# A change to a kernel

A Trainium2 kernel in Tile for eight cores. Each change is traced through the code before it is run; then its result is given, and at the end why.

## The reference

~~~python
import math
import jax
import jax.numpy as jnp
from jax import lax
import numpy as np
D_MODEL = 4096
BATCH = 1
SEQ = 256
DEPTH = 1
HEAD_DIM = 128
N_SB_HEADS = 16
N_DIL_HEADS = 16
SB_WIDTH = N_SB_HEADS * HEAD_DIM
DIL_WIDTH = N_DIL_HEADS * HEAD_DIM
MIX_WIDTH = SB_WIDTH + DIL_WIDTH
SPLIT_SIZES = (SB_WIDTH, SB_WIDTH, SB_WIDTH, SB_WIDTH, DIL_WIDTH, DIL_WIDTH, DIL_WIDTH, DIL_WIDTH)
IN_COLS = sum(SPLIT_SIZES)
SPLIT_POINTS = tuple(sum(SPLIT_SIZES[:i + 1]) for i in range(len(SPLIT_SIZES) - 1))
Q_BLOCK = 128
DIL_PAIRS = ((128, 1), (512, 4), (2048, 16))
ALIBI_MAX_BIAS = 8.0
EPS = 1e-6
kernel_name = 'hybrid_stickbreak_dilated_block'
def rmsnorm(x, g):
    xf = x.astype(jnp.float32)
    y = xf * lax.rsqrt(jnp.mean(xf * xf, axis=-1, keepdims=True) + EPS)
    return (y * g.astype(jnp.float32)).astype(x.dtype)
def split_heads(t, n_heads):
    b, s, _ = t.shape
    return t.reshape(b, s, n_heads, HEAD_DIM).transpose(0, 2, 1, 3)
def head_rmsnorm_merge(y, g):
    b, h, s, d = y.shape
    yf = y.astype(jnp.float32)
    yf = yf * lax.rsqrt(jnp.mean(yf * yf, axis=-1, keepdims=True) + EPS)
    return yf.transpose(0, 2, 1, 3).reshape(b, s, h * d) * g.astype(jnp.float32)
def alibi_slopes(n_heads):
    return jnp.exp2(-ALIBI_MAX_BIAS * jnp.arange(1, n_heads + 1, dtype=jnp.float32) / n_heads)
def stick_breaking_attention(q, k, v):
    b, h, s, d = q.shape
    nb = s // Q_BLOCK
    inv_sqrt_d = 1.0 / math.sqrt(d)
    kf = k.astype(jnp.float32)
    vf = v.astype(jnp.float32)
    qb = q.astype(jnp.float32).reshape(b, h, nb, Q_BLOCK, d).transpose(2, 0, 1, 3, 4)
    k_pos = jnp.arange(s)
    def one_block(args):
        qi, blk = args
        z = jnp.einsum('bhqd,bhkd->bhqk', qi, kf) * inv_sqrt_d
        q_pos = blk * Q_BLOCK + jnp.arange(Q_BLOCK)
        mask = k_pos[None, :] < q_pos[:, None]
        log_beta = jax.nn.log_sigmoid(z)
        log_one_minus = jnp.where(mask, jax.nn.log_sigmoid(-z), 0.0)
        suffix = lax.cumsum(log_one_minus, axis=3, reverse=True) - log_one_minus
        a = jnp.where(mask, jnp.exp(log_beta + suffix), 0.0)
        return jnp.einsum('bhqk,bhkd->bhqd', a, vf)
    out = lax.map(one_block, (qb, jnp.arange(nb)))
    return out.transpose(1, 2, 0, 3, 4).reshape(b, h, s, d)
def dilated_branch(q, k, v, slopes, window, dilation):
    b, h, s, d = q.shape
    n = window // dilation
    L = s // dilation
    Lp = -(-L // n) * n
    nb = Lp // n
    inv_sqrt_d = 1.0 / math.sqrt(d)
    def to_local(t):
        t = t.astype(jnp.float32).reshape(b, h, L, dilation, d).transpose(0, 1, 3, 2, 4)
        t = jnp.pad(t, ((0, 0), (0, 0), (0, 0), (0, Lp - L), (0, 0)))
        return t.reshape(b, h, dilation, nb, n, d)
    def with_prev(t):
        prev = jnp.pad(t, ((0, 0), (0, 0), (0, 0), (1, 0), (0, 0), (0, 0)))[:, :, :, :-1]
        return jnp.concatenate([prev, t], axis=4)
    ql = to_local(q)
    kw = with_prev(to_local(k))
    vw = with_prev(to_local(v))
    qi = jnp.arange(n)[:, None]
    ki = jnp.arange(2 * n)[None, :] - n
    steps = qi - ki
    blk = jnp.arange(nb)[:, None, None]
    valid = (steps >= 0)[None] & (steps <= n)[None] & ((blk * n + ki[None]) >= 0)
    dist = (steps * dilation).astype(jnp.float32)
    sc = jnp.einsum('bhrnqd,bhrnkd->bhrnqk', ql, kw) * inv_sqrt_d
    sc = sc - slopes[None, :, None, None, None, None] * dist
    sc = jnp.where(valid, sc, -jnp.inf)
    m = jnp.max(sc, axis=-1, keepdims=True)
    p = jnp.exp(sc - m)
    den = jnp.sum(p, axis=-1, keepdims=True)
    num = jnp.einsum('bhrnqk,bhrnkd->bhrnqd', p, vw)
    def from_local(t):
        x_dim = t.shape[-1]
        t = t.reshape(b, h, dilation, Lp, x_dim)[:, :, :, :L]
        return t.transpose(0, 1, 3, 2, 4).reshape(b, h, s, x_dim)
    return from_local(num), from_local(den), from_local(m)
def dilated_attention(q, k, v):
    slopes = alibi_slopes(q.shape[1])
    parts = [dilated_branch(q, k, v, slopes, w, r) for (w, r) in DIL_PAIRS]
    m_all = parts[0][2]
    for part in parts[1:]:
        m_all = jnp.maximum(m_all, part[2])
    num = sum(pn * jnp.exp(pm - m_all) for (pn, _, pm) in parts)
    den = sum(pd * jnp.exp(pm - m_all) for (_, pd, pm) in parts)
    return num / den
def setup_float32(seed: int = 0) -> dict:
    key = jax.random.key(0)
    ks = jax.random.split(key, 10)
    x = jax.random.normal(ks[0], (BATCH, SEQ, D_MODEL), jnp.float32)
    c = jax.random.normal(ks[1], (BATCH, D_MODEL), jnp.float32)
    w_ada = jax.random.normal(ks[2], (DEPTH, D_MODEL, 3 * D_MODEL), jnp.float32) * D_MODEL ** -0.5
    b_ada = 0.01 * jax.random.normal(ks[3], (DEPTH, 3 * D_MODEL), jnp.float32)
    g_norm = 1.0 + 0.1 * jax.random.normal(ks[4], (DEPTH, D_MODEL), jnp.float32)
    w_in = jax.random.normal(ks[5], (DEPTH, D_MODEL, IN_COLS), jnp.float32) * D_MODEL ** -0.5
    g_sb = 1.0 + 0.1 * jax.random.normal(ks[6], (DEPTH, SB_WIDTH), jnp.float32)
    g_dil = 1.0 + 0.1 * jax.random.normal(ks[7], (DEPTH, DIL_WIDTH), jnp.float32)
    w_out = jax.random.normal(ks[8], (DEPTH, MIX_WIDTH, D_MODEL), jnp.float32) * MIX_WIDTH ** -0.5
    g_final = 1.0 + 0.1 * jax.random.normal(ks[9], (D_MODEL,), jnp.float32)
    return {'x': x, 'c': c, 'w_ada': w_ada, 'b_ada': b_ada, 'g_norm': g_norm,
            'w_in': w_in, 'g_sb': g_sb, 'g_dil': g_dil, 'w_out': w_out, 'g_final': g_final}
def reference_float32(x, c, w_ada, b_ada, g_norm, w_in, g_sb, g_dil, w_out, g_final):
    cs = jax.nn.silu(c.astype(jnp.float32))
    for layer in range(DEPTH):
        mod = cs @ w_ada[layer].astype(jnp.float32) + b_ada[layer].astype(jnp.float32)
        shift, scale, gate = jnp.split(mod, 3, axis=-1)
        h = rmsnorm(x, g_norm[layer]).astype(jnp.float32) * (1.0 + scale[:, None, :]) + shift[:, None, :]
        proj = jnp.einsum('bsd,de->bse', h.astype(x.dtype), w_in[layer])
        sb_q, sb_k, sb_v, sb_z, dl_q, dl_k, dl_v, dl_z = jnp.split(proj, SPLIT_POINTS, axis=-1)
        y_sb = stick_breaking_attention(split_heads(sb_q, N_SB_HEADS), split_heads(sb_k, N_SB_HEADS),
                                        split_heads(sb_v, N_SB_HEADS))
        y_sb = head_rmsnorm_merge(y_sb, g_sb[layer]) * jax.nn.silu(sb_z.astype(jnp.float32))
        y_dl = dilated_attention(split_heads(dl_q, N_DIL_HEADS), split_heads(dl_k, N_DIL_HEADS),
                                 split_heads(dl_v, N_DIL_HEADS))
        y_dl = head_rmsnorm_merge(y_dl, g_dil[layer]) * jax.nn.silu(dl_z.astype(jnp.float32))
        y = jnp.concatenate([y_sb, y_dl], axis=-1).astype(x.dtype)
        out = jnp.einsum('bse,ed->bsd', y, w_out[layer])
        x = x + (gate[:, None, :] * out.astype(jnp.float32)).astype(x.dtype)
    return rmsnorm(x, g_final)
_drawn_inputs = setup_float32
def setup_float32(seed=0):
    import zlib
    import numpy as np
    out = dict(_drawn_inputs(seed))
    spreads = {}
    factors = {'b_ada': 4.867}
    for name, (base, spread) in spreads.items():
        noise = np.random.default_rng([zlib.crc32(name.encode()), seed]).standard_normal(out[name].shape)
        drawn = base * np.exp(spread * noise) if base else spread * noise
        out[name] = jnp.asarray(drawn.astype(out[name].dtype))
    for name, factor in factors.items():
        out[name] = (out[name] * factor).astype(out[name].dtype)
    return out
def setup_inputs():
    return {k: jnp.asarray(v).astype(jnp.bfloat16) for k, v in setup_float32(0).items()}
def reference(**inputs):
    out = reference_float32(**{k: v.astype(jnp.float32) for k, v in inputs.items()})
    return jax.tree.map(lambda v: v.astype(jnp.bfloat16), out)
~~~

## The kernel

This version passes the check below.

~~~python
import math
import numpy as np
import concourse.bass as bass
from concourse import mybir
from concourse.libnrt import PhysicalAddress, get_dma_mask_from_physical, logical_to_physical_core_id
NCORES = 8
D = 4096
S = 256
KT = D // 128
EPS = 1e-6
F32 = mybir.dt.float32
BF16 = mybir.dt.bfloat16
AF = mybir.ActivationFunctionType
ALU = mybir.AluOpType
GROUP = [list(range(NCORES))]
AXES = ("core_a", "core_b", "hbm")
def input_shard_spec():
    return {
        "g_sb": (None, AXES),
        "g_dil": (None, AXES),
        "w_out": (None, None, AXES),
        "g_final": (AXES,),
    }
def _constants():
    import ml_dtypes
    i = np.arange(128)
    ident = np.eye(128)
    ntri = -(i[:, None] >= i[None, :]).astype(np.float64)
    nones = -np.ones((128, 128))
    mean = np.full((128, 128), 1.0 / 128)
    neg = np.where(i[:, None] >= i[None, :], -1e30, 0.0)
    return np.concatenate([ident, ntri, nones, mean, neg], axis=1).astype(ml_dtypes.bfloat16)
def _dilated_bias():
    slopes = 2.0 ** (-8.0 * np.arange(1, 17) / 16)
    q = np.arange(S)[:, None]
    k = np.arange(S)[None, :]
    dist = q - k
    mult = ((dist >= 0) & (dist <= 128)).astype(int)
    for r in (4, 16):
        mult = mult + ((dist >= 0) & (dist % r == 0))
    logm = np.where(mult > 0, np.log(np.maximum(mult, 1)), 0.0)
    out = np.zeros((NCORES, 128, 2, 384), np.float32)
    for h in range(16):
        b = np.where(mult > 0, -slopes[h] * dist + logm, -1e30)
        out[h // 2, :, h % 2, 0:128] = b[0:128, 0:128]
        out[h // 2, :, h % 2, 128:384] = b[128:256, :]
    return out.reshape(NCORES, 128, 768)
def kernel(tc, ins, outs):
    nc = tc.nc
    out = outs[0]
    x, c, w_ada, b_ada = ins["x"], ins["c"], ins["w_ada"], ins["b_ada"]
    g_norm, w_in, g_sb, g_dil = ins["g_norm"], ins["w_in"], ins["g_sb"], ins["g_dil"]
    w_out, g_final = ins["w_out"], ins["g_final"]
    const_d = nc.inline_tensor(_constants(), name="const_bf")
    bias_d = nc.inline_tensor(_dilated_bias(), name="dil_bias")
    with (
        tc.sbuf_pool(name="const", bufs=1) as cp,
        tc.sbuf_pool(name="wts", bufs=21) as wp,
        tc.sbuf_pool(name="work", bufs=2) as wk,
        tc.psum_pool(name="pj", bufs=3) as pj,
        tc.psum_pool(name="pa", bufs=2) as pa,
        tc.psum_pool(name="pm", bufs=3) as pm,
    ):
        nc.scalar.preload_act_table_set("natural_log_exp_and_others")
        xr = cp.tile([128, 2, D], BF16, name="xr")
        def load_x(eng, rt, lo):
            eng.dma_start(out=xr[:, rt, lo:lo + 2048], in_=x[0, rt * 128:(rt + 1) * 128, lo:lo + 2048])
        crow = cp.tile([32, 128], BF16, name="crow")
        nc.sync.dma_start(out=crow[:], in_=c[0, :].rearrange("(a b) -> a b", b=128))
        cst = cp.tile([128, 640], BF16, name="cst")
        nc.sync.dma_start(out=cst[:], in_=const_d[:, :])
        load_x(nc.scalar, 0, 0)
        load_x(nc.scalar, 0, 2048)
        load_x(nc.sync, 1, 0)
        load_x(nc.sync, 1, 2048)
        pid_s = nc.sync.partition_id()
        pid_g = nc.gpsimd.partition_id()
        ident, ntri = cst[:, 0:128], cst[:, 128:256]
        nones, mean, neg = cst[:, 256:384], cst[:, 384:512], cst[:, 512:640]
        vec = cp.tile([108, 128], BF16, name="vec")
        bias = cp.tile([128, 768], F32, name="bias")
        nc.gpsimd.dma_start(out=vec[0:64, :], in_=b_ada[0, 0:8192].rearrange("(a b) -> a b", b=128))
        nc.gpsimd.dma_start(out=vec[64:96, :], in_=g_norm[0, :].rearrange("(a b) -> a b", b=128))
        nc.gpsimd.dma_start(out=vec[96:98, :], in_=g_sb[0, :].rearrange("(a b) -> a b", b=128))
        nc.gpsimd.dma_start(out=vec[98:100, :], in_=g_dil[0, :].rearrange("(a b) -> a b", b=128))
        nc.gpsimd.dma_start(out=vec[104:108, :], in_=g_final[:].rearrange("(a b) -> a b", b=128))
        nc.gpsimd.dma_start(
            out=vec[100:104, :],
            in_=b_ada[0, bass.ds(pid_g * 512 + 8192, 512)].rearrange("(a b) -> a b", b=128),
        )
        def late_loads():
            nc.sync.dma_start(out=bias[:], in_=bias_d[bass.ds(pid_s, 1), :, :].rearrange("a p f -> (a p) f"))
        xs = cp.tile([128, 2, 512], BF16, name="xs")
        ones32 = cp.tile([128, 1], F32, name="ones32")
        nc.vector.memset(ones32[:], 1.0)
        ones_col = cp.tile([128, 1], BF16, name="ones_col")
        nc.vector.memset(ones_col[:], 1.0)
        eps = cp.tile([128, 1], F32, name="eps")
        nc.vector.memset(eps[:], EPS)
        warm = cp.tile([128, 1], F32, name="warm")
        nc.scalar.activation(out=warm[:], in_=eps[:], func=AF.Ln)
        stream = []
        def wload(src, name, pieces=1):
            t = wp.tile([128, 8 * 256], BF16, name=name, tag="w")
            w = t[:].rearrange("p (k f) -> p k f", f=src.shape[-1])
            n = src.shape[1] // pieces
            for i in range(0, src.shape[1], n):
                d = nc.sync.dma_start(out=w[:, i:i + n, :], in_=src[:, i:i + n, :])
                depth = 3 if pieces == 1 else 4
                if len(stream) >= depth:
                    tc.add_manual_dep(
                        d.ins, stream[-depth].ins.name,
                        mybir.DependencyInfo(mybir.DependencyClass.Sync, mybir.DependencyReason.DATA),
                        reason="bounded DMA queue",
                    )
                stream.append(d)
            return w
        mod_off = (pid_s >> 2) * (D - 1024) + pid_s * 256
        def load_mod(quarter, q4):
            return wload(
                w_ada[0, q4 * 1024:(q4 + 1) * 1024, bass.ds(mod_off + quarter * 1024, 256)].rearrange(
                    "(k p) f -> p k f", p=128
                ), f"ada{quarter}{q4}",
            )
        def load_gate(q8):
            return wload(
                w_ada[0, q8 * 512:(q8 + 1) * 512, bass.ds(pid_s * 512 + 2 * D, 512)].rearrange(
                    "(k p) f -> p k f", p=128
                ), f"gate{q8}", 2,
            )
        def load_in(group, q4, pieces=1):
            return wload(
                w_in[0, q4 * 1024:(q4 + 1) * 1024, bass.ds(pid_s * 256 + group * 2048, 256)].rearrange(
                    "(k p) f -> p k f", p=128
                ), f"win{group}{q4}", pieces,
            )
        def load_out(q8):
            return wload(
                w_out[0, q8 * 512:(q8 + 1) * 512, :].rearrange("(k p) f -> p k f", p=128), f"wout{q8}", 2,
            )
        order = tc.manual_schedule(engines={mybir.EngineType.PE, mybir.EngineType.Activation, mybir.EngineType.DVE, mybir.EngineType.Pool})
        order.__enter__()
        cs = cp.tile([128, 32], BF16, name="cs")
        csf = cp.tile([128, 32], F32, name="csf")
        ident32 = cp.tile([128, 128], F32, name="ident32")
        order_in = (1, 0, 2, 3, 5, 4, 7, 6)
        win, wmod = {}, {}
        for q4 in range(4):
            wmod[0, q4] = load_mod(0, q4)
        sq = cp.tile([128, D], BF16, name="sq", tag="ys")
        sq2 = cp.tile([128, 1024], BF16, name="sq2", tag="yd")
        ss = cp.tile([128, 2, 6], F32, name="ss")
        rs = cp.tile([128, 2], F32, name="rs")
        diag = cp.tile([128, 2, 128], BF16, name="diag")
        hT = cp.tile([128, KT, S], BF16, name="hT", tag="hT")
        def squares_act(rt, i, lo, n):
            nc.scalar.activation(
                out=sq[:, 0:n], in_=xr[:, rt, lo:lo + n], func=AF.Square, accum_out=ss[:, rt, i:i + 1]
            )
        def squares_dve(rt, i, lo, n):
            return nc.vector.tensor_tensor_reduce(
                out=sq2[:, 0:n], in0=xr[:, rt, lo:lo + n], in1=xr[:, rt, lo:lo + n], scale=1.0, scalar=0.0,
                op0=ALU.mult, op1=ALU.add, accum_out=ss[:, rt, i:i + 1],
            )
        def rms(rt, n):
            r1 = rs[:, rt:rt + 1]
            nc.vector.tensor_reduce(out=r1, in_=ss[:, rt, 0:n], axis=mybir.AxisListType.X, op=ALU.add)
            nc.scalar.activation(out=r1, in_=r1, func=AF.Ln, scale=1.0 / D, bias=eps[:])
            nc.scalar.activation(out=r1, in_=r1, func=AF.Exp, scale=-0.5)
            nc.vector.tensor_scalar(out=diag[:, rt, :], in0=ident, scalar1=r1, scalar2=None, op0=ALU.mult)
        def transpose_x(rt, g):
            pool, tag = ((pa, "a"), (pj, "j"))[g % 2]
            tp = pool.tile([128, 4, 128], F32, name="tp", tag=tag)
            for j in range(4):
                kt = g * 4 + j
                nc.tensor.matmul(
                    tp[:, j, :], lhsT=xr[:, rt, kt * 128:(kt + 1) * 128], rhs=diag[:, rt, :],
                    start=(j == 0), stop=True, skip_group_check=True,
                )
            return tp
        def keep_x(rt, g, tp, on_act):
            dst = hT[:, g * 4:(g + 1) * 4, rt * 128:(rt + 1) * 128]
            if on_act:
                nc.scalar.copy(out=dst, in_=tp[:])
            else:
                nc.vector.tensor_copy(out=dst, in_=tp[:])
        def matvec(ps, nb, kt, w, first, last):
            n = w.shape[1]
            for k in range(n):
                for b in range(nb):
                    nc.tensor.matmul(
                        ps[:, b:b + 1], lhsT=w[:, k, b * 128:(b + 1) * 128], rhs=cs[:, kt + k:kt + k + 1],
                        start=(first and k == 0 and b == 0), stop=(last and k == n - 1), skip_group_check=True,
                    )
        mod_ps = {}
        sent = []
        def mod_chunks(quarter, chunks):
            if 0 in chunks:
                mod_ps[quarter] = pm.tile([128, 2], F32, name="modps", tag="m")
            for i in chunks:
                matvec(mod_ps[quarter], 2, i * 8, wmod[quarter, i], i == 0, i == 3)
        def mac(acc, w, kt, ks):
            for k in ks:
                s1 = csf[:, kt + k:kt + k + 1]
                if kt + k == mac_first[0]:
                    nc.vector.tensor_scalar(out=acc[:], in0=w[:, k, :], scalar1=s1, scalar2=None, op0=ALU.mult)
                else:
                    nc.vector.scalar_tensor_tensor(
                        out=acc[:], in0=w[:, k, :], scalar=s1, in1=acc[:], op0=ALU.mult, op1=ALU.add
                    )
        mac_first = [16]
        def mac_sum(ps, acc, nb):
            for b in range(nb):
                nc.tensor.matmul(
                    ps[:, b:b + 1], lhsT=acc[:, b * 128:(b + 1) * 128], rhs=ones32[:],
                    start=False, stop=True, skip_group_check=True,
                )
        def mod_send(quarter):
            mcol = cp.tile([128, 2], F32, name="mcol")
            sent.append(nc.vector.tensor_copy(out=mcol[:], in_=mod_ps[quarter][:]))
            mall = cp.tile([128, 8, 2], F32, name="mall")
            with tc.collective(replica_groups=GROUP, shared_outs=[mall[:]], sems=1) as cc:
                inc = cc.remote_dma_broadcast_einops(
                    mall[:], mcol[:], remote_sem=cc.sems[0], repeat="R p c -> S p R c"
                )
                cc.wait_inc(cc.sems[0], inc, acquire=[mall[:]])
            return mall
        def mod_cols(quarter, mall):
            m = mall[:].rearrange("p r c -> p (r c)")
            lo, hi = quarter * 8, quarter * 8 + 8
            sh = cp.tile([128, 8], F32, name="sh")
            sc = cp.tile([128, 8], F32, name="sc")
            nc.vector.tensor_tensor(out=sc[:], in0=m[:, 8:16], in1=cols[:, 64 + lo:64 + hi], op=ALU.mult)
            nc.vector.tensor_tensor(out=sh[:], in0=m[:, 0:8], in1=cols[:, lo:hi], op=ALU.add)
            nc.vector.tensor_tensor(out=sc[:], in0=sc[:], in1=g1[:, lo:hi], op=ALU.add)
            return sc, sh
        def mod_tile(dst, src, s1, s2, on_act):
            if on_act:
                nc.scalar.activation(out=dst, in_=src, func=AF.Identity, scale=s1, bias=s2)
            else:
                nc.vector.tensor_scalar(
                    out=dst, in0=src, scalar1=s1, scalar2=s2, op0=ALU.mult, op1=ALU.add
                )
        def mod_apply(quarter, mall):
            sc, sh = mod_cols(quarter, mall)
            for i in range(8):
                h = hT[:, quarter * 8 + i, :]
                mod_tile(h, h, sc[:, i:i + 1], sh[:, i:i + 1], i % 3 == 2)
        def proj(group, quarter, between=None):
            ps = pj.tile([128, 2, 256], F32, name="psj", tag="j")
            w = win[group, quarter]
            for k in range(8):
                if k == 4 and between is not None:
                    between()
                kt = quarter * 8 + k
                for t in range(2):
                    sl = slice(t * 128, (t + 1) * 128)
                    if group % 4 == 2:
                        nc.tensor.matmul(ps[:, t, :], lhsT=hT[:, kt, sl], rhs=w[:, k, :],
                                         start=(k == 0 and t == 0), stop=(k == 7), skip_group_check=True)
                    else:
                        nc.tensor.matmul(ps[:, t, :], lhsT=w[:, k, sl], rhs=hT[:, kt, :],
                                         start=(k == 0 and t == 0), stop=(k == 7), skip_group_check=True)
            return ps
        inv = 1.0 / math.sqrt(128.0)
        accs = cp.tile([128, 8, 2, 256], F32, name="accs")
        acc = {g: accs[:, g, :, :] for g in range(8)}
        def accumulate(group, quarter, out=None, between=None):
            ps = proj(group, quarter, between)
            scale = inv if group % 4 == 0 else 1.0
            if quarter == 0:
                nc.scalar.mul(out=acc[group], in_=ps[:], mul=scale)
            else:
                out = acc[group] if out is None else out
                nc.vector.scalar_tensor_tensor(
                    out=out, in0=ps[:], scalar=scale, in1=acc[group], op0=ALU.mult, op1=ALU.add
                )
        def kqv(group, name, between=None):
            t = wk.tile([128, 2, S], BF16, name=name)
            accumulate(group, 3, t[:], between)
            return t
        def silu_log(group):
            na = wk.tile([128, 2, S], F32, name="na")
            nc.scalar.activation(out=na[:], in_=acc[group], func=AF.Abs)
            nc.scalar.activation(out=na[:], in_=na[:], func=AF.Exp, scale=-1.0)
            nc.scalar.activation(out=na[:], in_=na[:], func=AF.Ln, bias=1.0)
            return na
        def silu_exp(group, na):
            nc.vector.scalar_tensor_tensor(
                out=na[:], in0=acc[group], scalar=0.0, in1=na[:], op0=ALU.min, op1=ALU.subtract
            )
            nc.scalar.activation(out=na[:], in_=na[:], func=AF.Exp)
        def silu_gain(group, gcol, na):
            z = acc[group]
            for h in range(2):
                nc.vector.scalar_tensor_tensor(
                    out=na[:, h, :], in0=z[:, h, :], scalar=gcol[:, h:h + 1], in1=na[:, h, :],
                    op0=ALU.mult, op1=ALU.mult,
                )
        def attend(probs, v):
            yps = pm.tile([128, 2, S], F32, name="yps", tag="m")
            for h in range(2):
                a = probs[h]
                nc.tensor.matmul(
                    yps[:, h, :], lhsT=v[:, 0, h * 128:(h + 1) * 128], rhs=a[:, 0:256],
                    start=(h == 0), stop=False, skip_group_check=True,
                )
                nc.tensor.matmul(
                    yps[:, h, 128:256], lhsT=v[:, 1, h * 128:(h + 1) * 128], rhs=a[:, 256:384],
                    start=False, stop=True, skip_group_check=True,
                )
            y2 = wk.tile([128, 2, S], BF16, name="y2")
            nc.scalar.activation(out=y2[:], in_=yps[:], func=AF.Square)
            return yps, y2
        def head_rstd(yps, y2, gain):
            msp = pm.tile([128, 2, S], F32, name="msp", tag="m")
            nc.tensor.matmul(
                msp[:].rearrange("p a b -> p (a b)"), lhsT=mean, rhs=y2[:].rearrange("p a b -> p (a b)"),
                start=True, stop=True,
            )
            nc.vector.tensor_tensor(out=gain[:], in0=yps[:], in1=gain[:], op=ALU.mult)
            rstd = wk.tile([128, 2, S], F32, name="rstd")
            nc.scalar.activation(out=rstd[:], in_=msp[:], func=AF.Ln, bias=eps[:])
            nc.scalar.activation(out=rstd[:], in_=rstd[:], func=AF.Exp, scale=-0.5)
            return rstd
        def exchange(gain, rstd, yT, every):
            nc.vector.tensor_tensor(out=yT[:], in0=gain[:], in1=rstd[:], op=ALU.mult)
            with tc.collective(replica_groups=GROUP, shared_outs=[every[:]], sems=1) as cc:
                inc = cc.remote_dma_broadcast_einops(
                    every[:], yT[:].rearrange("p h s -> p (h s)"), remote_sem=cc.sems[0],
                    repeat="R p f -> S p R f",
                )
                cc.wait_inc(cc.sems[0], inc, acquire=[every[:]])
        def mm(o, l, r, first=False):
            nc.tensor.matmul(o, lhsT=l, rhs=r, start=first, stop=True, skip_group_check=True)
        def sb_scores(kT, qT):
            zs, sps = [], []
            for h in range(2):
                z = pa.tile([128, 384], F32, name="z", tag="a")
                mm(z[:, 0:256], kT[:, h, 0:128], qT[:, h, :], True)
                mm(z[:, 256:384], kT[:, h, 128:256], qT[:, h, 128:256])
                mm(z[:, 0:128], ident, neg)
                mm(z[:, 256:384], ident, neg)
                zs.append(z)
            es = [wk.tile([128, 384], F32, name="e") for _ in range(2)]
            for h in range(2):
                nc.scalar.activation(out=es[h][:], in_=zs[h][:], func=AF.Abs)
            for h in range(2):
                nc.scalar.activation(out=es[h][:], in_=es[h][:], func=AF.Exp, scale=-1.0)
            for h in range(2):
                nc.scalar.activation(out=es[h][:], in_=es[h][:], func=AF.Ln, bias=1.0)
                sp = wk.tile([128, 384], BF16, name="sp")
                nc.vector.scalar_tensor_tensor(
                    out=sp[:], in0=zs[h][:], scalar=0.0, in1=es[h][:], op0=ALU.max, op1=ALU.add
                )
                sps.append(sp)
            return zs, sps
        def sb_probs(zs, sps):
            probs = []
            for z, sp in zip(zs, sps):
                mm(z[:, 0:256], ntri, sp[:, 0:256])
                mm(z[:, 128:256], nones, sp[:, 256:384])
                mm(z[:, 256:384], ntri, sp[:, 256:384])
                a = wk.tile([128, 384], BF16, name="a")
                nc.scalar.activation(out=a[:], in_=z[:], func=AF.Exp)
                probs.append(a)
            return probs
        parts = ((0, 128), (128, 384))
        def dil_scores(kT, qT):
            zs = []
            for h in range(2):
                z = pa.tile([128, 384], F32, name="zd", tag="a")
                mm(z[:, 0:128], qT[:, h, 0:128], kT[:, h, 0:128], True)
                mm(z[:, 128:384], qT[:, h, 128:256], kT[:, h, :])
                zs.append(z)
            return zs
        def dil_exp(z, h):
            s = wk.tile([128, 384], F32, name="s")
            nc.vector.tensor_tensor(out=s[:], in0=z[:], in1=bias[:, h * 384:(h + 1) * 384], op=ALU.add)
            m = wk.tile([128, 2], F32, name="m")
            p = wk.tile([128, 384], BF16, name="p")
            den = wk.tile([128, 2], F32, name="den")
            for t, (lo, hi) in enumerate(parts):
                nc.vector.tensor_reduce(
                    out=m[:, t:t + 1], in_=s[:, lo:hi], axis=mybir.AxisListType.X, op=ALU.max, negate=True
                )
                nc.scalar.activation(
                    out=p[:, lo:hi], in_=s[:, lo:hi], func=AF.Exp, bias=m[:, t:t + 1],
                    accum_out=den[:, t:t + 1],
                )
            return p, den
        def dil_divide(p, den):
            nc.vector.reciprocal(out=den[:], in_=den[:])
            for t, (lo, hi) in enumerate(parts):
                nc.vector.tensor_scalar(
                    out=p[:, lo:hi], in0=p[:, lo:hi], scalar1=den[:, t:t + 1], scalar2=None, op0=ALU.mult
                )
        def dil_probs(ps):
            probs = []
            for p in ps:
                pT = pa.tile([128, 384], BF16, name="pT", tag="a")
                for b in range(3):
                    nc.tensor.transpose(
                        out=pT[:, b * 128:(b + 1) * 128], in_=p[:, b * 128:(b + 1) * 128], identity=ident
                    )
                a = wk.tile([128, 384], BF16, name="a")
                nc.vector.tensor_copy(out=a[:], in_=pT[:])
                probs.append(a)
            return probs
        cps = pm.tile([128, 32], BF16, name="cps", tag="m")
        nc.tensor.transpose(out=cps[:], in_=crow[:], identity=cst[0:32, 0:32])
        ce = cp.tile([128, 32], F32, name="ce")
        nc.scalar.activation(out=ce[:], in_=cps[:], func=AF.Exp, scale=-1.0)
        nc.vector.tensor_scalar(out=ce[:], in0=ce[:], scalar1=1.0, scalar2=None, op0=ALU.add)
        nc.vector.reciprocal(out=ce[:], in_=ce[:])
        nc.vector.tensor_tensor(out=cs[:], in0=cps[:], in1=ce[:], op=ALU.mult)
        nc.vector.tensor_copy(out=csf[:], in_=cs[:])
        nc.vector.tensor_copy(out=ident32[:], in_=ident)
        def squares(rt, i):
            squares_act(rt, 2 * i, i * 2048, 1088)
            squares_dve(rt, 2 * i + 1, i * 2048 + 1088, 960)
        def turn(rt, g):
            for i in range(g, g + 2):
                keep_x(rt, i, transpose_x(rt, i), i % 2 == 1)
        squares(0, 0)
        squares(0, 1)
        rms(0, 4)
        squares(1, 0)
        turn(0, 0)
        squares(1, 1)
        rms(1, 4)
        mod_chunks(0, range(0, 1))
        turn(0, 2)
        turn(1, 0)
        mod_chunks(0, range(1, 2))
        turn(0, 4)
        mod_chunks(0, range(2, 3))
        turn(0, 6)
        mod_chunks(0, range(3, 4))
        mall = mod_send(0)
        turn(1, 2)
        nc.gpsimd.tensor_copy(out=xs[:, 0, :], in_=xr[:, 0, bass.ds(pid_g * 512, 512)])
        nc.gpsimd.tensor_copy(out=xs[:, 1, :], in_=xr[:, 1, bass.ds(pid_g * 512, 512)])
        for q in range(4):
            for i, group in enumerate(order_in):
                win[group, q] = load_in(group, q, 2 if q == 0 and i == 1 else 1)
                if q == 0 and i == 1:
                    tc.add_manual_dep(
                        stream[-1].ins, sent[0].ins.name,
                        mybir.DependencyInfo(mybir.DependencyClass.Sync, mybir.DependencyReason.DATA),
                        reason="the first exchange goes ahead of the weights",
                    )
                if 1 <= i <= 4 and q < 3:
                    wmod[q + 1, i - 1] = load_mod(q + 1, i - 1)
        late_loads()
        wouts = [load_out(q8) for q8 in range(4)]
        gates = [load_gate(q8) for q8 in range(6)]
        wouts += [load_out(q8) for q8 in range(4, 8)]
        gates += [load_gate(q8) for q8 in range(6, 8)]
        vps = pm.tile([128, 108], BF16, name="vps", tag="m")
        nc.tensor.transpose(out=vps[:], in_=vec[:], identity=cst[0:108, 0:108])
        cols = cp.tile([128, 108], F32, name="cols")
        nc.vector.tensor_copy(out=cols[:], in_=vps[:])
        g1 = cp.tile([128, 32], F32, name="g1")
        nc.vector.scalar_tensor_tensor(
            out=g1[:], in0=cols[:, 32:64], scalar=1.0, in1=cols[:, 64:96], op0=ALU.add, op1=ALU.mult
        )
        mod_apply(0, mall)
        malls = []
        gdiag = cp.tile([128, 4, 128], BF16, name="gdiag")
        xsT = cp.tile([128, 4, S], BF16, name="xsT")
        for q in range(3):
            mids = {5: (3, 4)}
            ends = {2: (0, 1), 3: (1, 2), 4: (2, 3)}
            for i, group in enumerate(order_in):
                def between(i=i):
                    if i in mids:
                        mod_chunks(q + 1, range(*mids[i]))
                        malls.append(mod_send(q + 1))
                    if i == 7:
                        mod_apply(q + 1, malls.pop())
                accumulate(group, q, between=between)
                if q == 0 and i < 2:
                    turn(1, 4 + 2 * i)
                if q == 1 and i == 1:
                    xps = pa.tile([128, 4, S], BF16, name="xps", tag="a")
                    for b in range(4):
                        for t in range(2):
                            nc.tensor.transpose(
                                out=xps[:, b, t * 128:(t + 1) * 128], in_=xs[:, t, b * 128:(b + 1) * 128],
                                identity=ident,
                            )
                    nc.scalar.copy(out=xsT[:], in_=xps[:])
                    for b in range(4):
                        nc.vector.tensor_scalar(
                            out=gdiag[:, b, :], in0=ident, scalar1=cols[:, 104 + b:105 + b], scalar2=None,
                            op0=ALU.mult,
                        )
                if i in ends:
                    mod_chunks(q + 1, range(*ends[i]))
        yT_s = cp.tile([128, 2, S], BF16, name="yT_s")
        yT_d = cp.tile([128, 2, S], BF16, name="yT_d")
        ys = cp.tile([128, 8, 512], BF16, name="ys", tag="ys")
        yd = cp.tile([128, 8, 512], BF16, name="yd")
        kT = kqv(1, "kT")
        qT = kqv(0, "qT")
        sc_s = []
        v = kqv(2, "v", lambda: sc_s.extend(sb_scores(kT, qT)))
        accumulate(3, 3)
        probs = sb_probs(*sc_s)
        gain = silu_log(3)
        kTd = kqv(5, "kT")
        yps, y2 = attend(probs, v)
        silu_exp(3, gain)
        rstd = []
        silu_gain(3, cols[:, 96:98], gain)
        qTd = kqv(4, "qT", lambda: rstd.append(head_rstd(yps, y2, gain)))
        exchange(gain, rstd[0], yT_s, ys)
        soft = []
        def overlap():
            zs = dil_scores(kTd, qTd)
            for h in range(2):
                soft.append(dil_exp(zs[h], h))
        accumulate(7, 3, between=overlap)
        for p, den in soft:
            dil_divide(p, den)
        v = kqv(6, "v")
        gain = silu_log(7)
        probs = dil_probs([p for p, _ in soft])
        ops = [pj.tile([128, 2, S], F32, name=f"ops{i}", tag="j") for i in range(2)]
        gps = pj.tile([128, 4], F32, name="gps", tag="j")
        def gate_chunks(chunks):
            for q8 in chunks:
                matvec(gps, 4, q8 * 4, gates[q8], q8 == 0, False)
        def project_out(q8):
            src = ys if q8 < 4 else yd
            for k in range(4):
                R, h = (q8 % 4) * 2 + k // 2, k % 2
                for b in range(4):
                    nc.tensor.matmul(
                        ops[b // 2][:, b % 2, :], lhsT=wouts[q8][:, k, b * 128:(b + 1) * 128],
                        rhs=src[:, R, h * S:(h + 1) * S], start=(q8 == 0 and k == 0 and b % 2 == 0),
                        stop=(q8 == 7 and k == 3), skip_group_check=True,
                    )
        yps, y2 = attend(probs, v)
        silu_exp(7, gain)
        silu_gain(7, cols[:, 98:100], gain)
        gate_chunks(range(0, 1))
        project_out(0)
        rstd = head_rstd(yps, y2, gain)
        exchange(gain, rstd, yT_d, yd)
        gacc = cp.tile([128, 512], F32, name="gacc")
        for q8 in (4, 5):
            mac(gacc, gates[q8], q8 * 4, range(4))
        for q8 in range(1, 4):
            project_out(q8)
            gate_chunks(range(q8, q8 + 1))
        for q8 in range(4, 8):
            project_out(q8)
            if q8 == 5:
                mac_sum(gps, gacc, 4)
            if q8 == 6:
                gate_chunks(range(6, 7))
        gate_chunks(range(7, 8))
        gate = cp.tile([128, 4], F32, name="gate")
        nc.vector.tensor_tensor(out=gate[:], in0=gps[:], in1=cols[:, 100:104], op=ALU.add)
        both = cp.tile([128, 2, 8, 257], F32, name="got", tag="hT")
        nc.gpsimd.memset(both[:], 0.0)
        gots = [both[:, t, :, :] for t in range(2)]
        pays = []
        for t in range(2):
            pay = cp.tile([128, 257], F32, name=f"pay{t}")
            x1 = wk.tile([128, 4, 128], BF16, name="x1")
            junk = wk.tile([128, 4, 128], BF16, name="junk")
            pss = pm.tile([128, 1], F32, name="pss", tag="m")
            tsl = slice(t * 128, (t + 1) * 128)
            for i in range(2):
                xp = pa.tile([128, 2, 128], F32, name="xp", tag="a")
                for b in (2 * i, 2 * i + 1):
                    nc.vector.scalar_tensor_tensor(
                        out=x1[:, b, :], in0=ops[i][:, b % 2, tsl], scalar=gate[:, b:b + 1], in1=xsT[:, b, tsl],
                        op0=ALU.mult, op1=ALU.add,
                    )
                    nc.tensor.matmul(
                        xp[:, b % 2, :], lhsT=x1[:, b, :], rhs=gdiag[:, b, :], start=(b % 2 == 0), stop=True,
                        skip_group_check=True,
                    )
                blk = slice(2 * i, 2 * i + 2)
                nc.scalar.activation(out=junk[:, blk, :], in_=x1[:, blk, :], func=AF.Square)
                for b in (2 * i, 2 * i + 1):
                    nc.tensor.matmul(
                        pss[:], lhsT=junk[:, b, :], rhs=ones_col[:], start=(b == 0), stop=(b == 3),
                        skip_group_check=True,
                    )
                dst = pay[:, i * 128:(i + 1) * 128].bitcast(BF16)
                if i == 0:
                    nc.scalar.copy(out=dst, in_=xp[:].rearrange("p b c -> p (b c)"))
                else:
                    nc.vector.tensor_copy(out=dst, in_=xp[:].rearrange("p b c -> p (b c)"))
            nc.vector.tensor_copy(out=pay[:, 256:257], in_=pss[:])
            pays.append(pay)
        order.__exit__(None, None, None)
        with tc.collective(replica_groups=GROUP, shared_outs=[both[:]], sems=2) as cc:
            for arm in tc.SwitchCoreId([mybir.EngineType.Pool], n=128):
                rank = arm.logical % 8
                base = arm.logical - rank
                if rank == 0:
                    cc.wait_entry_barrier(synchronizes=[both[:]])
                    n = sum(
                        bin(get_dma_mask_from_physical(
                            logical_to_physical_core_id(base + r), arm.pa.phys)).count("1")
                        for r in range(1, 8)
                    )
                    for t in range(2):
                        nc.gpsimd.tensor_copy(out=gots[t][:, 0, :], in_=pays[t][:])
                        cc.wait_inc(cc.sems[t], n, acquire=[gots[t]])
                else:
                    dst = PhysicalAddress.from_phys(logical_to_physical_core_id(base), node_id=arm.node_id_4)
                    for t in range(2):
                        cc.remote_dma(
                            gots[t][:, rank, :], pays[t][:], remote_sem=cc.sems[t],
                            pid=dst.pnc, routing_id=dst.rid,
                            dma_engine_mask=get_dma_mask_from_physical(arm.pa.phys, dst.phys),
                        )
        with tc.manual_schedule():
            for t in range(2):
                got = gots[t]
                rf = cp.tile([128, 1], F32, name=f"rf{t}")
                nc.vector.tensor_reduce(
                    out=rf[:], in_=got[:, :, 256:257].rearrange("p r o -> p (r o)"),
                    axis=mybir.AxisListType.X, op=ALU.add,
                )
                nc.scalar.activation(out=rf[:], in_=rf[:], func=AF.Ln, scale=1.0 / D, bias=eps[:])
                nc.scalar.activation(out=rf[:], in_=rf[:], func=AF.Exp, scale=-0.5)
                lo, hi = got[:, 0:6, 0:256].bitcast(BF16), got[:, 6:8, 0:256].bitcast(BF16)
                nc.vector.tensor_scalar(out=lo, in0=lo, scalar1=rf[:], scalar2=None, op0=ALU.mult)
                nc.scalar.mul(out=hi, in_=hi, mul=rf[:])
                with tc.If(pid_s == 0):
                    nc.sync.dma_start(
                        out=out[0, t * 128:(t + 1) * 128, :].rearrange("p (r f) -> p r f", r=8),
                        in_=got[:, :, 0:256].bitcast(BF16),
                    )
~~~

## The check

Each version is built for the chip and then run in the instruction-level simulator with its race detector on. The run must end, and the outputs must be finite and agree with the reference within bounds. A version can fail by a data race, a semaphore race, a deadlock, NaN or inf, wrong values, a read of memory that it has not written, or a refusal by the build. The simulator fills memory that was never written with NaN and refuses most reads of bytes that still belong to an earlier tile. Tile gives a tile its slot at its first write; tiles of one tag take their slots in the order in which the code first writes them, while other ready work may be reordered; a deadlock over slots is found when the kernel is built.

## Change 1, to the kernel above

~~~diff
--- before.py
+++ after.py
@@ -30,21 +30,16 @@
     mean = np.full((128, 128), 1.0 / 128)
     neg = np.where(i[:, None] >= i[None, :], -1e30, 0.0)
     return np.concatenate([ident, ntri, nones, mean, neg], axis=1).astype(ml_dtypes.bfloat16)
-def _dilated_bias():
-    slopes = 2.0 ** (-8.0 * np.arange(1, 17) / 16)
-    q = np.arange(S)[:, None]
-    k = np.arange(S)[None, :]
-    dist = q - k
+def _key_counts():
+    import ml_dtypes
+    dist = np.arange(S)[:, None] - np.arange(S)[None, :]
     mult = ((dist >= 0) & (dist <= 128)).astype(int)
     for r in (4, 16):
         mult = mult + ((dist >= 0) & (dist % r == 0))
-    logm = np.where(mult > 0, np.log(np.maximum(mult, 1)), 0.0)
-    out = np.zeros((NCORES, 128, 2, 384), np.float32)
-    for h in range(16):
-        b = np.where(mult > 0, -slopes[h] * dist + logm, -1e30)
-        out[h // 2, :, h % 2, 0:128] = b[0:128, 0:128]
-        out[h // 2, :, h % 2, 128:384] = b[128:256, :]
-    return out.reshape(NCORES, 128, 768)
+    return np.concatenate([mult[0:128, 0:128], mult[128:256]], axis=1).astype(ml_dtypes.bfloat16)
+def _slopes():
+    s = -(2.0 ** (-8.0 * np.arange(1, 17) / 16)).astype(np.float32)
+    return np.ascontiguousarray(np.broadcast_to(s.reshape(NCORES, 1, 2), (NCORES, 128, 2)))
 def kernel(tc, ins, outs):
     nc = tc.nc
     out = outs[0]
@@ -52,7 +47,8 @@
     g_norm, w_in, g_sb, g_dil = ins["g_norm"], ins["w_in"], ins["g_sb"], ins["g_dil"]
     w_out, g_final = ins["w_out"], ins["g_final"]
     const_d = nc.inline_tensor(_constants(), name="const_bf")
-    bias_d = nc.inline_tensor(_dilated_bias(), name="dil_bias")
+    count_d = nc.inline_tensor(_key_counts(), name="key_counts")
+    slope_d = nc.inline_tensor(_slopes(), name="slopes")
     with (
         tc.sbuf_pool(name="const", bufs=1) as cp,
         tc.sbuf_pool(name="wts", bufs=21) as wp,
@@ -79,6 +75,10 @@
         nones, mean, neg = cst[:, 256:384], cst[:, 384:512], cst[:, 512:640]
         vec = cp.tile([108, 128], BF16, name="vec")
         bias = cp.tile([128, 768], F32, name="bias")
+        count = cp.tile([128, 384], BF16, name="count")
+        slope = cp.tile([128, 2], F32, name="slope")
+        dist = cp.tile([128, 384], F32, name="dist")
+        base = cp.tile([128, 384], F32, name="base")
         nc.gpsimd.dma_start(out=vec[0:64, :], in_=b_ada[0, 0:8192].rearrange("(a b) -> a b", b=128))
         nc.gpsimd.dma_start(out=vec[64:96, :], in_=g_norm[0, :].rearrange("(a b) -> a b", b=128))
         nc.gpsimd.dma_start(out=vec[96:98, :], in_=g_sb[0, :].rearrange("(a b) -> a b", b=128))
@@ -88,8 +88,11 @@
             out=vec[100:104, :],
             in_=b_ada[0, bass.ds(pid_g * 512 + 8192, 512)].rearrange("(a b) -> a b", b=128),
         )
+        nc.gpsimd.dma_start(out=slope[:], in_=slope_d[bass.ds(pid_g, 1), :, :].rearrange("a p f -> (a p) f"))
+        nc.gpsimd.iota(dist[:, 0:128], [[-1, 128]], base=0, channel_multiplier=1, allow_small_or_imprecise_dtypes=True)
+        nc.gpsimd.iota(dist[:, 128:384], [[-1, 256]], base=128, channel_multiplier=1, allow_small_or_imprecise_dtypes=True)
         def late_loads():
-            nc.sync.dma_start(out=bias[:], in_=bias_d[bass.ds(pid_s, 1), :, :].rearrange("a p f -> (a p) f"))
+            nc.sync.dma_start(out=count[:], in_=count_d[:, :])
         xs = cp.tile([128, 2, 512], BF16, name="xs")
         ones32 = cp.tile([128, 1], F32, name="ones32")
         nc.vector.memset(ones32[:], 1.0)
@@ -435,10 +438,10 @@
         mod_chunks(0, range(1, 2))
         turn(0, 4)
         mod_chunks(0, range(2, 3))
-        turn(0, 6)
         mod_chunks(0, range(3, 4))
         mall = mod_send(0)
-        turn(1, 2)
+        turn(0, 6)
+        late = [transpose_x(1, g) for g in (2, 3)]
         nc.gpsimd.tensor_copy(out=xs[:, 0, :], in_=xr[:, 0, bass.ds(pid_g * 512, 512)])
         nc.gpsimd.tensor_copy(out=xs[:, 1, :], in_=xr[:, 1, bass.ds(pid_g * 512, 512)])
         for q in range(4):
@@ -452,7 +455,8 @@
                     )
                 if 1 <= i <= 4 and q < 3:
                     wmod[q + 1, i - 1] = load_mod(q + 1, i - 1)
-        late_loads()
+            if q == 0:
+                late_loads()
         wouts = [load_out(q8) for q8 in range(4)]
         gates = [load_gate(q8) for q8 in range(6)]
         wouts += [load_out(q8) for q8 in range(4, 8)]
@@ -465,7 +469,16 @@
         nc.vector.scalar_tensor_tensor(
             out=g1[:], in0=cols[:, 32:64], scalar=1.0, in1=cols[:, 64:96], op0=ALU.add, op1=ALU.mult
         )
+        spin = pm.tile([128, 512], F32, name="spin", tag="m")
+        def spins(n):
+            for i in range(n):
+                nc.tensor.matmul(
+                    spin[:], lhsT=ident, rhs=cst[:, 0:512], start=True, stop=True, skip_group_check=True
+                )
+        spins(2)
         mod_apply(0, mall)
+        keep_x(1, 2, late[0], False)
+        keep_x(1, 3, late[1], True)
         malls = []
         gdiag = cp.tile([128, 4, 128], BF16, name="gdiag")
         xsT = cp.tile([128, 4, S], BF16, name="xsT")
@@ -482,6 +495,19 @@
                 accumulate(group, q, between=between)
                 if q == 0 and i < 2:
                     turn(1, 4 + 2 * i)
+                if q == 2 and i == 0:
+                    nc.gpsimd.tensor_scalar(out=base[:], in0=count[:], scalar1=1.0, scalar2=None, op0=ALU.max)
+                    nc.scalar.activation(out=base[:], in_=base[:], func=AF.Ln)
+                    out_of = bias[:, 0:384]
+                    nc.gpsimd.tensor_scalar(
+                        out=out_of, in0=count[:], scalar1=0.0, scalar2=-1e30, op0=ALU.is_equal, op1=ALU.mult
+                    )
+                    nc.gpsimd.tensor_tensor(out=base[:], in0=base[:], in1=out_of, op=ALU.add)
+                if q == 2 and i in (3, 4):
+                    nc.vector.scalar_tensor_tensor(
+                        out=bias[:, (i - 3) * 384:(i - 2) * 384], in0=dist[:], scalar=slope[:, i - 3:i - 2],
+                        in1=base[:], op0=ALU.mult, op1=ALU.add,
+                    )
                 if q == 1 and i == 1:
                     xps = pa.tile([128, 4, S], BF16, name="xps", tag="a")
                     for b in range(4):
@@ -532,9 +558,9 @@
         def gate_chunks(chunks):
             for q8 in chunks:
                 matvec(gps, 4, q8 * 4, gates[q8], q8 == 0, False)
-        def project_out(q8):
+        def project_out(q8, ks=range(4)):
             src = ys if q8 < 4 else yd
-            for k in range(4):
+            for k in ks:
                 R, h = (q8 % 4) * 2 + k // 2, k % 2
                 for b in range(4):
                     nc.tensor.matmul(
@@ -542,19 +568,22 @@
                         rhs=src[:, R, h * S:(h + 1) * S], start=(q8 == 0 and k == 0 and b % 2 == 0),
                         stop=(q8 == 7 and k == 3), skip_group_check=True,
                     )
+        warm_ps = pm.tile([128, 512], F32, name="warm_ps", tag="m")
+        for i in range(2):
+            nc.tensor.matmul(warm_ps[:], lhsT=ident, rhs=cst[:, 0:512], start=True, stop=True, skip_group_check=True)
         yps, y2 = attend(probs, v)
         silu_exp(7, gain)
         silu_gain(7, cols[:, 98:100], gain)
-        gate_chunks(range(0, 1))
-        project_out(0)
+        project_out(0, range(0, 2))
         rstd = head_rstd(yps, y2, gain)
+        project_out(0, range(2, 4))
         exchange(gain, rstd, yT_d, yd)
         gacc = cp.tile([128, 512], F32, name="gacc")
         for q8 in (4, 5):
             mac(gacc, gates[q8], q8 * 4, range(4))
         for q8 in range(1, 4):
             project_out(q8)
-            gate_chunks(range(q8, q8 + 1))
+            gate_chunks(range(0, 2) if q8 == 1 else range(q8, q8 + 1))
         for q8 in range(4, 8):
             project_out(q8)
             if q8 == 5:
@@ -597,7 +626,9 @@
                     nc.scalar.copy(out=dst, in_=xp[:].rearrange("p b c -> p (b c)"))
                 else:
                     nc.vector.tensor_copy(out=dst, in_=xp[:].rearrange("p b c -> p (b c)"))
-            nc.vector.tensor_copy(out=pay[:, 256:257], in_=pss[:])
+            nc.vector.tensor_scalar(
+                out=pay[:, 256:257], in0=pss[:], scalar1=1.0 / D, scalar2=EPS / NCORES, op0=ALU.mult, op1=ALU.add
+            )
             pays.append(pay)
         order.__exit__(None, None, None)
         with tc.collective(replica_groups=GROUP, shared_outs=[both[:]], sems=2) as cc:
@@ -630,13 +661,18 @@
                     out=rf[:], in_=got[:, :, 256:257].rearrange("p r o -> p (r o)"),
                     axis=mybir.AxisListType.X, op=ALU.add,
                 )
-                nc.scalar.activation(out=rf[:], in_=rf[:], func=AF.Ln, scale=1.0 / D, bias=eps[:])
+                nc.scalar.activation(out=rf[:], in_=rf[:], func=AF.Ln)
                 nc.scalar.activation(out=rf[:], in_=rf[:], func=AF.Exp, scale=-0.5)
-                lo, hi = got[:, 0:6, 0:256].bitcast(BF16), got[:, 6:8, 0:256].bitcast(BF16)
-                nc.vector.tensor_scalar(out=lo, in0=lo, scalar1=rf[:], scalar2=None, op0=ALU.mult)
-                nc.scalar.mul(out=hi, in_=hi, mul=rf[:])
-                with tc.If(pid_s == 0):
-                    nc.sync.dma_start(
-                        out=out[0, t * 128:(t + 1) * 128, :].rearrange("p (r f) -> p r f", r=8),
-                        in_=got[:, :, 0:256].bitcast(BF16),
-                    )
+                for half in range(2):
+                    lo, hi = half * 4, half * 4 + 3
+                    a, b = got[:, lo:hi, 0:256].bitcast(BF16), got[:, hi:hi + 1, 0:256].bitcast(BF16)
+                    nc.vector.tensor_scalar(out=a, in0=a, scalar1=rf[:], scalar2=None, op0=ALU.mult)
+                    nc.scalar.mul(out=b, in_=b, mul=rf[:])
+            with tc.If(pid_s == 0):
+                for t in range(2):
+                    for half in range(2):
+                        lo, hi = half * 4, half * 4 + 4
+                        nc.sync.dma_start(
+                            out=out[0, t * 128:(t + 1) * 128, lo * 512:hi * 512].rearrange("p (r f) -> p r f", r=4),
+                            in_=gots[t][:, lo:hi, 0:256].bitcast(BF16),
+                        )
~~~

### Trace

1. Hunks in diff order.
 - `_dilated_bias` becomes `_key_counts` (128×384, BF16) and `_slopes` (8×128×2, F32).
 - New `const` tiles: `count`, `slope`, `dist`, `base`.
 - A Pool DMA fills `slope`, two Pool iotas fill `dist`, and `late_loads` fills `count`, now called after q = 0.
 - `mod_send(0)` moves ahead of `turn(0, 6)`. `turn(1, 2)` splits into `late` (one "a" and one "j" tile), kept after `mod_apply(0, mall)`.
 - `spin` and `warm_ps` are added on tag "m".
 - The bias is built during q = 2 on Pool, ACT and DVE.
 - `project_out` gains `ks`, and gate chunk 0 moves to after `project_out(1)`.
 - `pay[:, 256:257]` now carries `pss/D + EPS/8`.
 - The final Ln loses its scale and `eps` bias, scaling is split by halves, and output goes by four DMAs.

2. Is the bias equal to the old table? `dist[:, 0:128]` is p − j, and `dist[:, 128:384]` is 128 + p − j. These are the old `q - k` for rows 0..127 with columns 0..127, and for rows 128..255. `_key_counts` concatenates `mult[0:128, 0:128]` and `mult[128:256]`, the same layout. `base` becomes ln(max(mult, 1)), and `is_equal` followed by `mult` gives −1e30 where the count is 0 and 0 elsewhere. For core 3, `s.reshape(8,1,2)` row 3 is heads 6 and 7, as with `h // 2`. At i = 3 the slice is 0:384 with `slope[:, 0:1]`, and at i = 4 it is 384:768 with `slope[:, 1:2]`. Masked entries are −1e30 plus a small number. The values agree.

3. Who writes these bytes before they are read? `count` comes from the sync DMA issued after the q = 0 loads and is read by Pool at q = 2. `slope` and `dist` are written before `manual_schedule` opens. `out_of` aliases `bias[:, 0:384]`: Pool writes it, Pool reads it in the `tensor_tensor`, and DVE overwrites it at i = 3. These are ordinary tile accesses, whose dependencies Tile tracks. All Pool operands are SBUF, so the PSUM ban does not arise. `count` has one writer, `base` is rebound as a Python integer only after its last tile use, and `.count("1")` is a string method.

4. Do the late transposes lock PSUM? In `turn(0, 6)`, g = 6 takes "a" and g = 7 takes "j". Then `late` takes the second "a" (g = 2) and another "j" (g = 3). Before `keep_x(1, 2, ...)` PE has only the `vps` transpose and `spins(2)`, both on "m". `mod_apply(0, mall)` touches kt 0..7, filled by `turn(0, 0)` and `turn(1, 0)`. The keeps write kt 8..15 for row tile 1, first needed by `mod_apply(1)` at q = 0, i = 7. The next "a" tile is g = 4, after the q = 0, i = 0 group, and the copies that free the slots precede it in every engine's order. No cycle forms.

5. Tag "m" has three slots. The sequence is `cps`, `modps` 0, `vps`, `spin`, `modps` 1 and so on. `spin` takes the `cps` slot, long since read. `spin` is never read, and its accessors are PE matmuls alone, so it frees when they finish. Each writes 512 F32 columns, exactly one bank. `warm_ps` comes after both the `yps` and `msp` tiles of the first half; `yps` was read by the DVE gain multiply and `msp` by the ACT Ln, all earlier. Both close.

6. Tag "j" at the tail: `ops0`, `ops1`, `gps` fill three slots, and the first writes now run `ops0`, `ops1`, `gps`. Nothing else uses "j" afterwards. The first gate matmul still has `start` true (q8 == 0, k == 0, b == 0) and comes first in its bank; chunks run 0, 1, 2, 3, then `mac_sum`, then 6, 7. `project_out(0, range(0, 2))` has the k == 0 starts, and k = 2, 3 follow with start false. The gate sum is complete.

7. Does holding `gates[0]` longer jam the 21 weight slots? Wout and gate tiles number 8 + 8 = 16, fewer than 21, so all fit once the input weights are consumed. That closes the question. Moving `mod_send(0)` does not affect the manual dependence on `sent[0]`: its four `wmod` loads precede the dependent load in the stream.

8. Space grows by about 768 + 8 + 1536 + 1536 bytes, under 4 KiB plus padding. Summing the tiles: const about 84,200, wts 86,016, work about 31,300, together near 201,500 before the change and 205,500 after. The limit is about 208 KiB, so it fits.

9. The final norm on rank 0: slots 0..7 of column 256 each hold `pss/4096 + 1e-6/8`. The sum is mean + 1e-6, so the Ln without bias and Exp(−0.5) give the right factor. Output slices `lo * 512:hi * 512` match `[:, lo:hi, 0:256]` bitcast to 512 BF16 per slot, and the halves cover ranks 0..3 and 4..7.

10. What do ranks 1..7 compute there? Only the store is guarded by `tc.If(pid_s == 0)`. The `tensor_reduce`, Ln, Exp and scalings stand outside it and run on every core. On those ranks `both` has `nc.gpsimd.memset(both[:], 0.0)`. The local copy into `gots[t][:, 0, :]` is inside `if rank == 0`, and every `cc.remote_dma` targets `base`, that is rank 0. So column 256 stays 0 in all eight slots, and `rf` = 0.

11. Before the change, Ln took `bias=eps[:]`, so it saw 1e-6 and stayed finite. Now `activation(out=rf[:], in_=rf[:], func=AF.Ln)` sees exactly 0. The EPS share travels in `pay`, which never reaches `both` on these ranks. The logarithm of zero is −inf; the Trainium skill says zero is answered with a per-function special result but does not give Ln's. Exp of −0.5 · (−inf) is +inf, and then `tensor_scalar` forms 0 · inf = NaN over `a`, with `nc.scalar.mul` doing the same over `b`.

12. Does it reach the output? It does not: the store runs only on core 0, whose `rf` is finite. The non-finite values are on the way, in seven of eight cores, on every schedule. Whether the run objects to a non-finite intermediate rests on the check, which names finite outputs; the printed lines do not show the checker.

13. Weighing: steps 2 to 9 close. Steps 10 and 11 give a certain −inf, inf and NaN on ranks 1..7 at the first tail Ln, with no ordering fault ahead of them. The forecast is a failure by non-finite values met on the way; the remaining chance of a pass is that only core 0's stored output is inspected.

Verdict before the run: it produces NaN or inf (chance of passing: 17 in 100).

### Result

The version produced NaN or inf.

~~~text
concourse.bass_interp.WorkerFailure: Worker process crashed during simulation: 3 (exit code 1), 4 (exit code 1), 6 (exit code 1), 7 (exit code 1)
Worker 3 raised bass_rust.NonfiniteError: dt.float32@rf0_2118_set:[[1, 128], [1, 1]]_acted has 128 nonfinite elements, 100%
(The other workers' errors are in this exception's `raised`, and on stderr.)
~~~

## Trying a fix

Steps 10 and 11 found it: `rf0` is the `rf` tile at t = 0, and 128 nonfinite elements, 100%, is its whole column on worker 3, whose statistics column holds only the memset zeros. A nonzero filler in `both` gives the unused ranks a positive sum.

~~~diff
--- before.py
+++ after.py
@@ -595,5 +595,5 @@
         nc.vector.tensor_tensor(out=gate[:], in0=gps[:], in1=cols[:, 100:104], op=ALU.add)
         both = cp.tile([128, 2, 8, 257], F32, name="got", tag="hT")
-        nc.gpsimd.memset(both[:], 0.0)
+        nc.gpsimd.memset(both[:], 1.0)
         gots = [both[:, t, :, :] for t in range(2)]
         pays = []
~~~

On ranks 1 to 7 column 256 now sums to 8, so Ln and Exp(-0.5) are finite for both t. The F32 filler read as BF16 gives 0 and 1, which scale finitely. Rank 0 overwrites all eight slots and keeps its values. No instruction, byte or ordering edge is added. What remains is a later fault in the split scaling or the four stores, which the stop may have hidden. Chance of passing: 88 in 100.

The patched version passed the check.

The run confirms that a positive filler in `both` removes the non-finite values, and that the split scaling and four stores pass. The patch cures the fault in the simulator (it was not run on a chip) and keeps the whole change. Ranks 1 to 7 still compute results that nobody stores. Guarding the tail arithmetic for rank 0, as well as the store, would be another place to mend, which no run tested.

## Why change 1 failed

A guard on a store does not guard the arithmetic before it, and that arithmetic must have a valid input on each core that runs it. The rule comes from the code; that the run ends at a non-finite intermediate comes from the message. Before the change `scale=1.0 / D, bias=eps[:]` protected the Ln: an empty column gave ln(1e-6), which is finite.

On a chip the non-finite values would stay on cores that store no output, so only the checker objects.

The trace in hindsight. Steps 10 and 11 decided it and hold. The result settles step 12's doubt: the run does object to a non-finite intermediate, although the store is confined to core 0. Step 11's later inf and NaN are not shown, since the message already stops at `rf0`. The message lists workers 3, 4, 6 and 7, which are ranks 2, 3, 5 and 6; ranks 1, 4 and 7 rest on the code. The patched version's pass bears out the value that Ln reads as the cause.

To carry over. When an epsilon moves from a bias on the receiver into a sent payload, check what Ln sees on cores that receive no payload but still run the guarded store's arithmetic.
